# Final RMS norm and output scaling: rows split between the Vector and GpSimd engines, with the closing matmul, activation and store sequences reordered

A Trainium2 kernel in raw Bass, reviewed for correctness before it was run.

## The reference

~~~python
import math
import jax, jax.numpy as jnp
from jax import lax
import numpy as np
D_MODEL = 1024
BATCH = 1
SEQ = 512
DEPTH = 2
DEC_BATCH = 8
DEC_SEQ = 4
PAST_LEN = 256
PAGE_SIZE = 128
N_A = DEPTH // 2
N_B = DEPTH - N_A
MEM_TOKENS = 256
MEM_HEADS = 4
MEM_HEAD_DIM = D_MODEL // 16
MEM_WIDTH = MEM_HEADS * MEM_HEAD_DIM
MIX_WIDTH = D_MODEL - MEM_WIDTH
POOL_WINDOWS = (2, 4, 8, 16)
POOL_GROUPS = len(POOL_WINDOWS)
GROUP_WIDTH = MIX_WIDTH // POOL_GROUPS
POOL_HIST = max(POOL_WINDOWS) - 1
DIFF_HEAD_DIM = 64
DIFF_HEADS = MIX_WIDTH // (2 * DIFF_HEAD_DIM)
DIFF_V_DIM = 2 * DIFF_HEAD_DIM
D_FF = 4 * D_MODEL
ROPE_THETA = 10000.0
Q_BLOCK = 128
RMS_EPS = 1e-6
NEG_INF = -1e30
kernel_name = "yoco_pool_diffattn_mem_decoder_step"
def rmsnorm(x, g):
    xf = x.astype(jnp.float32)
    y = xf * lax.rsqrt(jnp.mean(xf * xf, axis=-1, keepdims=True) + RMS_EPS)
    return (y * g.astype(jnp.float32)).astype(x.dtype)
def rope(x, pos):
    d = x.shape[-1]
    inv = 1.0 / (ROPE_THETA ** (jnp.arange(0, d, 2, dtype=jnp.float32) / d))
    ang = pos.astype(jnp.float32)[:, None] * inv[None, :]
    shape = (1, pos.shape[0]) + (1,) * (x.ndim - 3) + (d,)
    cos = jnp.concatenate([jnp.cos(ang), jnp.cos(ang)], axis=-1).reshape(shape)
    sin = jnp.concatenate([jnp.sin(ang), jnp.sin(ang)], axis=-1).reshape(shape)
    xf = x.astype(jnp.float32)
    rot = jnp.concatenate([-xf[..., d // 2:], xf[..., :d // 2]], axis=-1)
    return (xf * cos + rot * sin).astype(x.dtype)
def multi_scale_pool(u, pos):
    L = u.shape[1]
    c = jnp.cumsum(u.astype(jnp.float32), axis=1)
    outs = []
    for g, w in enumerate(POOL_WINDOWS):
        cg = c[:, :, g]
        prev = jnp.pad(cg, ((0, 0), (w, 0), (0, 0)))[:, :L]
        cnt = jnp.minimum(w, pos + 1).astype(jnp.float32)
        outs.append((cg - prev) / cnt[None, :, None])
    mean = jnp.stack(outs, axis=2)
    return (mean - u.astype(jnp.float32)).astype(u.dtype)
def diff_core(q, k, v, q_pos, k_pos, lam):
    s = jnp.einsum('bqhjd,bkhjd->bhjqk', q, k, preferred_element_type=jnp.float32) * (DIFF_HEAD_DIM ** -0.5)
    mask = k_pos[None, :] <= q_pos[:, None]
    s = jnp.where(mask[None, None, None], s, NEG_INF)
    p = jax.nn.softmax(s, axis=-1)
    a = p[:, :, 0] - lam * p[:, :, 1]
    return jnp.einsum('bhqk,bkhe->bqhe', a.astype(v.dtype), v)
def memory_attention(q, mk, mv):
    s = jnp.einsum('bqhd,bmhd->bhqm', q, mk, preferred_element_type=jnp.float32) * (MEM_HEAD_DIM ** -0.5)
    p = jax.nn.softmax(s, axis=-1)
    return jnp.einsum('bhqm,bmhd->bqhd', p.astype(mv.dtype), mv)
def trunk(x, pos, pool_hist, mem_k, mem_v, past_k, past_v, p):
    B, T, _ = x.shape
    pool_new = []
    k_new = v_new = k_all = v_all = None
    for l in range(DEPTH):
        if l == N_A:
            hk = rmsnorm(x, p['kv_norm'])
            k_new = rope((hk @ p['w_k']).reshape(B, T, DIFF_HEADS, 2, DIFF_HEAD_DIM), pos)
            v_new = (hk @ p['w_v']).reshape(B, T, DIFF_HEADS, DIFF_V_DIM)
            if past_k is None:
                k_all, v_all = k_new, v_new
            else:
                k_all = jnp.concatenate([past_k, k_new], axis=1)
                v_all = jnp.concatenate([past_v, v_new], axis=1)
        h = rmsnorm(x, p['norm1'][l])
        z = h @ p['w_in'][l]
        z_mix, z_mem = z[..., :MIX_WIDTH], z[..., MIX_WIDTH:]
        if l < N_A:
            u = z_mix.reshape(B, T, POOL_GROUPS, GROUP_WIDTH)
            if pool_hist is None:
                ext, pos_ext = u, pos
            else:
                hist = pool_hist[l].reshape(B, POOL_HIST, POOL_GROUPS, GROUP_WIDTH)
                ext = jnp.concatenate([hist, u], axis=1)
                pos_ext = jnp.concatenate([pos[0] - POOL_HIST + jnp.arange(POOL_HIST, dtype=pos.dtype), pos])
            pooled = multi_scale_pool(ext, pos_ext)[:, -T:]
            pool_new.append(ext[:, -POOL_HIST:].reshape(B, POOL_HIST, MIX_WIDTH))
            mix = jnp.einsum('btgc,gcd->btgd', pooled, p['w_pool'][l]).reshape(B, T, MIX_WIDTH) * p['pool_scale'][l]
        else:
            j = l - N_A
            lam_init = 0.8 - 0.6 * math.exp(-0.3 * l)
            lam = (jnp.exp(jnp.sum(p['lambda_q1'][j].astype(jnp.float32) * p['lambda_k1'][j].astype(jnp.float32)))
                   - jnp.exp(jnp.sum(p['lambda_q2'][j].astype(jnp.float32) * p['lambda_k2'][j].astype(jnp.float32)))
                   + lam_init)
            q = rope(z_mix.reshape(B, T, DIFF_HEADS, 2, DIFF_HEAD_DIM), pos)
            k_pos = jnp.arange(k_all.shape[1])
            if past_k is None and T % Q_BLOCK == 0 and T >= Q_BLOCK:
                nblk = T // Q_BLOCK
                qb = q.reshape(B, nblk, Q_BLOCK, DIFF_HEADS, 2, DIFF_HEAD_DIM).transpose(1, 0, 2, 3, 4, 5)
                pb = pos.reshape(nblk, Q_BLOCK)
                ob = lax.map(lambda a: diff_core(a[0], k_all, v_all, a[1], k_pos, lam), (qb, pb))
                o = ob.transpose(1, 0, 2, 3, 4).reshape(B, T, DIFF_HEADS, DIFF_V_DIM)
            else:
                o = diff_core(q, k_all, v_all, pos, k_pos, lam)
            o = rmsnorm(o, p['subln'][j]) * (1.0 - lam_init)
            mix = o.reshape(B, T, MIX_WIDTH)
        mem_out = memory_attention(z_mem.reshape(B, T, MEM_HEADS, MEM_HEAD_DIM), mem_k[l], mem_v[l]).reshape(B, T, MEM_WIDTH)
        x = x + jnp.concatenate([mix, mem_out], axis=-1) @ p['w_out'][l]
        h2 = rmsnorm(x, p['norm2'][l])
        x = x + jnp.square(jax.nn.relu(h2 @ p['w_mlp1'][l])) @ p['w_mlp2'][l]
    y = rmsnorm(x, p['final_norm'])
    return y, jnp.stack(pool_new, axis=0), k_new, v_new
def setup_inputs(seed: int = 0) -> dict:
    key = jax.random.key(seed)
    ks = jax.random.split(key, 32)
    f32 = jnp.float32
    n_pages = PAST_LEN // PAGE_SIZE
    n_used = DEC_BATCH * n_pages
    n_pool = n_used + n_used // 4
    page_table = jax.random.permutation(ks[0], n_pool)[:n_used].reshape(DEC_BATCH, n_pages).astype(jnp.int32)
    nrm = lambda k, s, sc: jax.random.normal(k, s, f32) * sc
    return {
        'x_prompt': nrm(ks[1], (BATCH, SEQ, D_MODEL), 1.0),
        'x_sample': nrm(ks[2], (DEC_BATCH, DEC_SEQ, D_MODEL), 1.0),
        'state_pool': nrm(ks[3], (N_A, DEC_BATCH, POOL_HIST, MIX_WIDTH), 1.0),
        'cache_mem_k': nrm(ks[4], (DEPTH, DEC_BATCH, MEM_TOKENS, MEM_HEADS, MEM_HEAD_DIM), 1.0),
        'cache_mem_v': nrm(ks[5], (DEPTH, DEC_BATCH, MEM_TOKENS, MEM_HEADS, MEM_HEAD_DIM), 1.0),
        'cache_k': nrm(ks[6], (n_pool, PAGE_SIZE, DIFF_HEADS, 2, DIFF_HEAD_DIM), 1.0),
        'cache_v': nrm(ks[7], (n_pool, PAGE_SIZE, DIFF_HEADS, DIFF_V_DIM), 1.0),
        'page_table': page_table,
        'mem_prompt': nrm(ks[8], (BATCH, MEM_TOKENS, D_MODEL), 1.0),
        'norm1': 1.0 + nrm(ks[9], (DEPTH, D_MODEL), 0.05),
        'norm2': 1.0 + nrm(ks[10], (DEPTH, D_MODEL), 0.05),
        'final_norm': 1.0 + nrm(ks[11], (D_MODEL,), 0.05),
        'kv_norm': 1.0 + nrm(ks[12], (D_MODEL,), 0.05),
        'mem_norm': 1.0 + nrm(ks[13], (D_MODEL,), 0.05),
        'w_in': nrm(ks[14], (DEPTH, D_MODEL, D_MODEL), D_MODEL ** -0.5),
        'w_out': nrm(ks[15], (DEPTH, D_MODEL, D_MODEL), D_MODEL ** -0.5),
        'w_mem_k': nrm(ks[16], (DEPTH, D_MODEL, MEM_WIDTH), D_MODEL ** -0.5),
        'w_mem_v': nrm(ks[17], (DEPTH, D_MODEL, MEM_WIDTH), D_MODEL ** -0.5),
        'w_pool': nrm(ks[18], (N_A, POOL_GROUPS, GROUP_WIDTH, GROUP_WIDTH), GROUP_WIDTH ** -0.5),
        'pool_scale': 1.0 + nrm(ks[19], (N_A, MIX_WIDTH), 0.1),
        'w_k': nrm(ks[20], (D_MODEL, MIX_WIDTH), D_MODEL ** -0.5),
        'w_v': nrm(ks[21], (D_MODEL, MIX_WIDTH), D_MODEL ** -0.5),
        'lambda_q1': nrm(ks[22], (N_B, DIFF_HEAD_DIM), 0.1),
        'lambda_k1': nrm(ks[23], (N_B, DIFF_HEAD_DIM), 0.1),
        'lambda_q2': nrm(ks[24], (N_B, DIFF_HEAD_DIM), 0.1),
        'lambda_k2': nrm(ks[25], (N_B, DIFF_HEAD_DIM), 0.1),
        'subln': 1.0 + nrm(ks[26], (N_B, DIFF_V_DIM), 0.05),
        'w_mlp1': nrm(ks[27], (DEPTH, D_MODEL, D_FF), D_MODEL ** -0.5),
        'w_mlp2': nrm(ks[28], (DEPTH, D_FF, D_MODEL), D_FF ** -0.5),
    }
def reference(x_prompt, x_sample, state_pool, cache_mem_k, cache_mem_v, cache_k, cache_v, page_table, mem_prompt,
              norm1, norm2, final_norm, kv_norm, mem_norm, w_in, w_out, w_mem_k, w_mem_v, w_pool, pool_scale,
              w_k, w_v, lambda_q1, lambda_k1, lambda_q2, lambda_k2, subln, w_mlp1, w_mlp2):
    p = dict(norm1=norm1, norm2=norm2, final_norm=final_norm, kv_norm=kv_norm, w_in=w_in, w_out=w_out,
             w_pool=w_pool, pool_scale=pool_scale, w_k=w_k, w_v=w_v, lambda_q1=lambda_q1, lambda_k1=lambda_k1,
             lambda_q2=lambda_q2, lambda_k2=lambda_k2, subln=subln, w_mlp1=w_mlp1, w_mlp2=w_mlp2)
    Bp, Tp, _ = x_prompt.shape
    Bs, Ts, _ = x_sample.shape
    hm = rmsnorm(mem_prompt, mem_norm)
    mem_k_prompt = jnp.einsum('bmd,lde->lbme', hm, w_mem_k).reshape(DEPTH, Bp, MEM_TOKENS, MEM_HEADS, MEM_HEAD_DIM)
    mem_v_prompt = jnp.einsum('bmd,lde->lbme', hm, w_mem_v).reshape(DEPTH, Bp, MEM_TOKENS, MEM_HEADS, MEM_HEAD_DIM)
    pos_p = jnp.arange(Tp, dtype=jnp.int32)
    y_prompt, pool_prompt, k_prompt, v_prompt = trunk(x_prompt, pos_p, None, mem_k_prompt, mem_v_prompt, None, None, p)
    n_pages = page_table.shape[1]
    past_k = cache_k[page_table].reshape(Bs, n_pages * PAGE_SIZE, DIFF_HEADS, 2, DIFF_HEAD_DIM)
    past_v = cache_v[page_table].reshape(Bs, n_pages * PAGE_SIZE, DIFF_HEADS, DIFF_V_DIM)
    pos_s = PAST_LEN + jnp.arange(Ts, dtype=jnp.int32)
    y_sample, pool_sample, k_sample, v_sample = trunk(x_sample, pos_s, state_pool, cache_mem_k, cache_mem_v, past_k, past_v, p)
    return (y_prompt, y_sample, pool_prompt, mem_k_prompt, mem_v_prompt, k_prompt, v_prompt, pool_sample, k_sample, v_sample)
_drawn_inputs = setup_inputs
def setup_inputs(seed=0):
    import zlib
    import numpy as np
    out = dict(_drawn_inputs(seed))
    spreads = {}
    factors = {'lambda_q1': 18.28,
     'lambda_k1': 64.0,
     'lambda_q2': 64.0,
     'lambda_k2': 64.0,
     'subln': 3.684}
    for name, (base, spread) in spreads.items():
        noise = np.random.default_rng([zlib.crc32(name.encode()), seed]).standard_normal(out[name].shape)
        drawn = base * np.exp(spread * noise) if base else spread * noise
        out[name] = __import__('jax').numpy.asarray(drawn.astype(out[name].dtype))
    for name, factor in factors.items():
        out[name] = (out[name] * factor).astype(out[name].dtype)
    return out
~~~

## The kernel before

This version passed the check below.

Parts that the change does not touch are left out, as marked.

~~~python
import concourse.bass as bass
from concourse import mybir
from contextlib import ExitStack
import math
import numpy as np
D = 1024
P = 128
KT = D // P
PROMPT, REQS, STEPS = 512, 8, 4
SAMPLE = REQS * STEPS
TOK = PROMPT + SAMPLE
HALF = TOK // 2
SLOTS = 3
SHIFT = 14.0
PAST, PAGE = 256, 128
PAGES = PAST // PAGE
MEM, MEM_PAIRS, HD = 256, 2, 64
MIXT = 6
HIST = 15
WINDOWS = (2, 4, 8, 16)
EXT = 16 + PROMPT + REQS * (HIST + STEPS)
HEADS = 6
QT = PROMPT // P
SCALE = 64 ** -0.5
EPS = 1e-6
NEG = -1e30
CLAMP, BIG, BIG_END = 1.6e18, 2.0 ** -68, 2.0 ** -8
SUB = 2.0 ** -8
LAM_INIT = 0.8 - 0.6 * math.exp(-0.3)
U_MEM, U_IN0, U_POOL, U_OUT0, U_MLP0 = 0, 8, 16, 22, 30
U_IN1, U_K, U_V, U_OUT1, U_MLP1 = 94, 102, 108, 114, 122
N_UNITS = 186
POOL_COLS = 3 * P
BLOCKS = 4
KQ = KT // 2
SUMS = 6
BANK_A, BANK_B, BANK_C, BANK_D = range(4, 8)
UP_BANK = (BANK_A, BANK_C, BANK_B, BANK_D, BANK_A, BANK_C, BANK_D)
PAIRS, DOWNS, MLP_UNITS, LOOPS = 16, 32, 64, 3
FIRST_DOWN = 2
PLAIN = 2 * FIRST_DOWN
PLAIN_ORDER = (4, 5, 6, 0, 1, 2, 3, 7)
MIXED = PAIRS - FIRST_DOWN
# ... lines 44 to 49 left out
RAW, HL, PS, TS = 4, 2, 2, 4
IN_ORDER = [[6, 7, 4, 5, 3, 1, 2, 0],
            [6, 7, 0, 1, 2, 3, 4, 5]]
POOL_TILES = IN_ORDER[0][2:]
POOL_OUT = [5, 4, 3, 2, 1, 0]
R_MEM, R_IN0, R_MLP0, R_IN1, R_MLP1, R_FINAL = range(6)
G_MEM, G_IN0, G_MLP0, G_IN1, G_KV, G_MLP1, G_FINAL = range(7)
C_GAIN = 0
C_PSCALE = C_GAIN + 7 * KT
C_SUBLN = C_PSCALE + MIXT
C_LAM = C_SUBLN + 1
C_PARAM = C_LAM + 256
GROUP = 40
K_IDENT = 0
K_CAUSAL = K_IDENT + P
K_DMASK = K_CAUSAL + P
K_SEL = K_DMASK + 4 * SAMPLE
K_ROWJ = K_SEL + 2 * GROUP
K_INVW = K_ROWJ + 2
K_TAB = K_INVW + MIXT
K_CONST = K_TAB + MIXT * 16
DECODE_AT = (8, 12, 17, 23)
WEIGHTS_AT = (14, 18)
TURN_BANK = (2, 3, 4, 5, 6, 7)
def attention_items(layer):
    items = [("mem", pr, i) for pr in range(MEM_PAIRS) for i in range(QT)]
    items.insert(1, ("memdec", 0, 0))
    items.insert(5, ("memdec", 1, 0))
    if layer == 1:
        heads = [("diff", h, i) for h in range(HEADS) for i in range(QT)]
        for c in range(REQS // 2):
            heads.insert(DECODE_AT[c], ("decode", c, 0))
        items += heads
    return items
ITEMS = attention_items(0) + attention_items(1)
L0_ITEMS = len(attention_items(0))
EARLY_HEADS = 4
EARLY = QT * EARLY_HEADS
Y_STORES = [(0, 0, 4), (0, 4, 8), (1, 0, 3), (1, 3, 6), (1, 6, 8)]
FIRST_HEAD = 2 * L0_ITEMS
def build(nc, xT, memT, hist, params, consts, ropes, weights, memK, memV, cacheK, cacheV, pages,
          o_y, o_pool, o_memk, o_memv, o_k, o_v, o_pools, o_vs):
    F32, F32R, I32 = mybir.dt.float32, mybir.dt.float32r, mybir.dt.int32
    ALU, ACT, AX = mybir.AluOpType, mybir.ActivationFunctionType, mybir.AxisListType
    ctx = ExitStack()
    with ctx:
        base = nc.sbuf_base
        slab_bytes = 212800
        ctx.enter_context(nc.sbuf_tensor("slab", [P, slab_bytes // 4], F32))
        top = [(base + 31) // 32 * 32]
        end = base + slab_bytes
        def take(n_bytes):
            at = top[0]
            top[0] += (n_bytes + 31) // 32 * 32
# ... lines 104 to 109 left out
        X = new("residual", [P, KT, TOK])
        a_at, b_at = take(8 * KT * TOK), take(8 * KT * TOK)
        A = place("operand_a", [P, 2, KT, TOK], F32R, a_at)
        B = place("operand_b", [P, 2, KT, TOK], F32R, b_at)
        z_at = take(4 * KT * TOK)
        Z = place("projected", [P, KT, TOK], F32, z_at)
# ... lines 116 to 118 left out
        T = place("staging", [P, TS, TOK], F32, t_at)
        sq_at = take(12 * TOK)
        SQ = place("squares", [P, 2, TOK], F32, sq_at)
# ... lines 122 to 162 left out
        O = place("attention_out", [P, 24, P], F32, b_at)
# ... lines 164 to 168 left out
        PT = [T[:, s, 0:512] for s in range(2)]
        ps = ctx.enter_context(nc.psum_tensor("psum", [P, 8, 512], F32))
        ident = con[:, K_IDENT:K_IDENT + P]
        causal = con[:, K_CAUSAL:K_CAUSAL + P]
        def gain(g, k):
            return par[:, C_GAIN + g * KT + k:C_GAIN + g * KT + k + 1]
        epsc, lam_n, gsub, sgn = tiny[:, 0:1], tiny[:, 1:2], tiny[:, 2:3], tiny[:, 3:4]
# ... lines 176 to 184 left out
        NS = MIXT * SAMPLE
        small = [T[:, 2 + i // 2, (i % 2) * NS:(i % 2) * NS + NS] for i in range(4)]
        def sem(name):
            return ctx.enter_context(nc.semaphore(name))
# ... lines 189 to 208 left out
        q_swapped, k_swapped = sem("q_swapped"), sem("k_swapped")
        q_roped, k_roped = sem("q_roped"), sem("k_roped")
        scored, biased, exped = sem("scored"), sem("biased"), sem("exped")
        weighted, turned, copied = sem("weighted"), sem("turned"), sem("copied")
        mixed, drained = sem("mixed"), sem("drained")
        squared, clamped = sem("squared"), sem("clamped")
        new_mixed, new_added = sem("new_mixed"), sem("new_added")
        decode_mixed, decode_copied = sem("decode_mixed"), sem("decode_copied")
        memdec_mixed, memdec_copied = sem("memdec_mixed"), sem("memdec_copied")
        sub_mean = sem("sub_mean")
        sub_root, sub_rms, sub_mm = sem("sub_root"), sem("sub_rms"), sem("sub_mm")
        sub_sample, sample_lo = sem("sub_sample"), sem("sample_lo")
        sub_scaled, sub_turned = sem("sub_scaled"), sem("sub_turned")
        const_ready, mask_ready = sem("const_ready"), sem("mask_ready")
        lam_dot, lam_exp = sem("lam_dot"), sem("lam_exp")
        y_ready = sem("y_ready")
        half_done, half_added, rms_spread = sem("half_done"), sem("half_added"), sem("rms_spread")
        stored = sem("stored")
        tok_raw, tok_hi, tok_lo = sem("tok_raw"), sem("tok_hi"), sem("tok_lo")
        tok_mixed, late_hi, late_lo = sem("tok_mixed"), sem("late_hi"), sem("late_lo")
        up_sum, up_hi, up_lo = sem("up_sum"), sem("up_hi"), sem("up_lo")
        up_done, up_copied, up_read = sem("up_done"), sem("up_copied"), sem("up_read")
        up_joined = sem("up_joined")
        even_done, even_out = sem("even_done"), sem("even_out")
        v_stored, k_stored = sem("v_stored"), sem("k_stored")
        memk_stored, memv_stored = sem("memk_stored"), sem("memv_stored")
        pool_stored, pools_stored = sem("pool_stored"), sem("pools_stored")
        act_order, dve_order, pool_order = sem("act_order"), sem("dve_order"), sem("pool_order")
        lo_of = lambda k: slice(k * P, (k + 1) * P)
        class Order:
            def __init__(self, eng, s):
                self.eng, self.sem, self.n = eng, s, 0
            def step(self, ins):
                self.n += 1
                ins.then_inc(self.sem, 1)
            def settle(self):
                self.eng.wait_ge(self.sem, self.n)
            def chain(self, ins):
# ... lines 247 to 250 left out
        CUT = 2 * P
        STAT_AT = ((0, P), (2 * P, 3 * P, TOK - P))
        def half(hf):
            return slice(CUT, TOK) if hf else slice(0, CUT)
        def half_cols(hf):
            return TOK - CUT if hf else CUT
        def half_stats(hf):
            return rr[:, 3 * hf:3 * hf + len(STAT_AT[hf])]
        def half_rms(hf):
            return ps[:, 4 + hf, 0:half_cols(hf)]
        def unit_cols(u):
# ... lines 262 to 272 left out
        def up_source(q, s):
            s1, s2 = memKT[:, 0].rearrange("p a b -> p (a b)"), memVt[:, 0].rearrange("p a b -> p (a b)")
            return (raw[:, s, 0:D // 2], s1, s2, raw[:, s + 1, 0:D // 2], raw[:, s, D // 2:D], s2,
                    raw[:, s + 1, D // 2:D])[q]
        def up_tokens(h2, q, r, kk):
            first, second = slice(0, HALF), slice(HALF, TOK)
            if q in (0, 1):
# ... lines 280 to 306 left out
        EARLY_DONE = FIRST_HEAD + ITEMS[FIRST_HEAD:].index(("diff", EARLY_HEADS - 1, QT - 1)) + 3
        DEC = [n for n, it in enumerate(ITEMS) if it[0] in ("memdec", "decode")]
        MEMDEC = [n for n, it in enumerate(ITEMS) if it[0] == "memdec"]
        def memdec_rows(n):
            return T[:, n % 2, MEM:2 * MEM]
        DECODE = [n for n, it in enumerate(ITEMS) if it[0] == "decode"]
# ... lines 313 to 316 left out
        def _(sp):
# ... lines 318 to 394 left out
            load_mlp(U_MLP0)
            sp.wait_ge(unit_done, U_MLP0 + pair_unit(PAIRS - 1) + 2)
            load_chunks(DEC[2])
            load_units(U_IN1, U_K)
            load_chunks(DEC[3])
            load_units(U_K, U_K + 3)
            sp.wait_ge(mixed, DEC[3] + 1)
            sp.dma_start(rope[:, :, :], ropes).then_inc(rope_loaded, 16)
            load_units(U_K + 3, U_OUT1 + HL)
            sp.wait_ge(pg_loaded, 16)
            for n in DEC[4:]:
                load_chunks(n)
            load_units(U_OUT1 + HL, U_MLP1)
            load_mlp(U_MLP1)
            for hf, k0, k1 in Y_STORES:
                sp.wait_ge(y_ready, KT * hf + k1)
                sp.dma_start(o_y[:, k0:k1, half(hf)], Z[:, k0:k1, half(hf)]).then_inc(stored, 16)
            sp.wait_ge(stored, 16 * len(Y_STORES))
        @block.tensor
        def _(pe):
            def unit(u, j, act, kts=tuple(range(KT)), cols=TOK, ready=None, base_kt=0, first=False, mid=None, late=None):
                pe.wait_ge(weight_lo, u + 1)
                if not first:
                    pe.wait_ge(unit_out, u - PS + 1)
                n = cols // 2 if cols == TOK else cols
                for q, k in enumerate(kts):
                    if ready:
                        ready(k)
                    if mid and q == len(kts) // 2:
                        mid()
                    if late and q == 3 * len(kts) // 4:
                        late()
                    w = lambda r: split[:, j % HL, r, lo_of(k - base_kt)]
                    for wr, ar in ((0, 0), (0, 1), (1, 0)):
                        for hf in range(cols // n):
# ... lines 430 to 432 left out
                mm.then_inc(unit_done, 1)
            def norm_sum(r, cols=TOK):
                pe.wait_ge(sq_summed, (KT - 1) * (r + 1))
                n = cols // 2 if cols == TOK else cols
# ... lines 437 to 439 left out
                mm.then_inc(norm_mm, 1)
            def final_norm(hf):
                pe.wait_ge(sq_summed, (KT - 1) * (R_FINAL + 1) - 1)
                pe.wait_ge(sq_ready, KT * (R_FINAL + 1) + hf)
# ... lines 444 to 447 left out
                mm.then_inc(norm_mm, 1)
            def final_spread(hf):
                pe.wait_ge(rms_ready, R_FINAL + hf + 1)
                for c, t in enumerate(STAT_AT[hf]):
                    new = c * P
                    skip = half(hf).start + new - t
                    mm = pe.matmul(ps[:, 4 + hf, new:new + P - skip], half_stats(hf)[:, c:c + 1].to_broadcast([P, P]),
                                   ident[:, skip:P], start=True, stop=True)
                mm.then_inc(rms_spread, 1)
            def normed(g):
                return lambda k: pe.wait_ge(norm_lo, KT * g + k + 1)
            def mlp(u0, h2, hidden, g, r, final=False):
                l = int(r == R_MLP1)
                def up_pair(n):
                    pair = pair_index(l, n)
                    for q in range(7):
# ... lines 464 to 478 left out
                            pe.wait_ge(up_read, 3 * pair + 1)
                        if q == 6:
                            pe.wait_ge(up_read, 3 * pair + 2)
                        for kk in range(KQ):
                            if n == FIRST_DOWN and q == 2:
                                pe.wait_ge(tok_lo, KQ * l + kk + 1)
                            for wr, ar in ((0, 0), (0, 1), (1, 0)):
                                mm = pe.matmul(up_bank(UP_BANK[q]), up_split(q)[:, wr, lo_of(kk)],
                                               up_tokens(h2, q, ar, kk),
                                               start=(kk == 0 and wr == 0 and ar == 0),
                                               stop=(kk == KQ - 1 and wr == 1))
                        if q < SUMS:
                            mm.then_inc(up_done, 1)
                        else:
                            mm.then_inc(unit_done, 2)
                def down_rows(d, h, cols, at):
                    c = d // 4
                    for kk in range(KQ):
                        if d % 4 == 0 and h == 0:
                            pe.wait_ge(hid_lo, DOWNS * l + 4 * c + kk + 1)
                        w = lambda wr: split[:, d % HL, wr, h * D // 2 + kk * P:h * D // 2 + (kk + 1) * P]
                        for wr, ar in ((0, 0), (0, 1), (1, 0)):
                            for bank, part in zip(at, cols):
                                mm = pe.matmul(ps[:, bank, 0:part.stop - part.start], w(wr),
                                               hidden[:, ar, 4 * (c % 2) + kk, part],
                                               start=(kk == 0 and wr == 0 and ar == 0),
                                               stop=(kk == KQ - 1 and wr == 1))
                    return mm
                tokens = (slice(0, HALF), slice(HALF, TOK))
                def down(d):
                    pe.wait_ge(weight_lo, u0 + down_unit(d) + 1)
                    if d:
                        pe.wait_ge(even_out, DOWNS * l + d)
                    else:
                        pe.wait_ge(unit_out, u0 + PLAIN)
                    down_rows(d, 0, tokens, (0, 1)).then_inc(even_done, 1)
                    if d:
                        pe.wait_ge(unit_out, u0 + down_unit(d - 1) + 1)
                    if final and d == DOWNS - 1:
                        for hf in range(2):
                            down_rows(d, 1, (half(hf),), (2 + hf,)).then_inc(half_done, 1)
                        for hf in range(2):
                            final_norm(hf)
                            final_spread(hf)
                    else:
                        down_rows(d, 1, tokens, (2, 3)).then_inc(unit_done, 1)
                def up_plain(j):
                    pe.wait_ge(weight_lo, u0 + j + 1)
                    pe.wait_ge(unit_out, u0 + j - PS + 1)
                    for k in PLAIN_ORDER:
                        if j == 0:
                            pe.wait_ge(norm_lo, KT * g + k + 1)
                        if j == 0 and k < KQ:
                            pe.wait_ge(late_lo, KQ * l + k + 1)
                        for wr, ar in ((0, 0), (0, 1), (1, 0)):
                            for hf in range(2):
                                act = hidden[:, ar, KQ + k, 0:HALF] if hf and k < KQ else h2[:, ar, k, tokens[hf]]
                                mm = pe.matmul(ps[:, 2 * (j % PS) + hf, 0:HALF], split[:, j % HL, wr, lo_of(k)], act,
                                               start=(k == PLAIN_ORDER[0] and wr == 0 and ar == 0),
                                               stop=(k == PLAIN_ORDER[-1] and wr == 1))
                    mm.then_inc(unit_done, 1)
                for j in range(PLAIN):
# ... lines 541 to 672 left out
            def memdec_turn(n):
                pe.wait_ge(memdec_copied, MEMDEC.index(n) + 1)
                for pr in range(MEM_PAIRS):
                    mm = pe.transpose(ps[:, 7, MEM + pr * P:MEM + (pr + 1) * P], memdec_rows(n)[:, pr * P:(pr + 1) * P],
                                      ident)
                mm.then_inc(mixed, 1)
            def decode_turn(n):
                pe.wait_ge(decode_copied, DECODE.index(n) + 1)
                for hh in range(3):
                    mm = pe.transpose(ps[:, 7, lo_of(hh)], decode_rows(n)[:, lo_of(hh)], ident)
# ... lines 683 to 713 left out
            def cat_ready(k):
                if k >= 6:
                    pe.wait_ge(cat_lo, 1)
                else:
                    pe.wait_ge(unit_out, U_POOL + POOL_OUT.index(k) + 1)
            pe.wait_ge(const_ready, 1)
            for u in range(8):
# ... lines 721 to 752 left out
            for j, o in enumerate(POOL_OUT):
                pair = o // 3
                kts = [3 * pair + k for k in ((0, 1), (0, 1, 2), (1, 2))[o % 3]]
                pe.wait_ge(mix_lo, max(POOL_TILES.index(k) for k in kts) + 1)
                unit(U_POOL + j, j, A, kts=kts, base_kt=3 * pair)
            for j in range(KT):
# ... lines 759 to 802 left out
            def first_units(u):
# ... lines 804 to 818 left out
                turn_head(4)
                pe.wait_ge(drained, len(ITEMS))
                turn_head(5)
                for h in range(HEADS):
# ... lines 823 to 835 left out
        def _(act):
            own = Order(act, act_order)
            def weight_high(u, s, turn_value, first=False):
# ... lines 839 to 841 left out
                n = unit_cols(u)
                act.activation(split[:, s % HL, 0, 0:n], raw[:, s, 0:n], ACT.Copy).then_inc(weight_hi, 1)
            def high(u):
                if u < N_UNITS:
                    weight_high(u, u % RAW, 16 * (u // RAW + 1), u < HL)
            def norm_high(g, k, src, dst):
                act.activation(dst, src, ACT.Copy, scale=gain(g, k)).then_inc(norm_hi, 1)
            def square(r, k, src, cols):
                if k >= 2 or r:
                    act.wait_ge(sq_summed, (KT - 1) * r + (max(k - 2, 1) if k >= 2 else 0))
                act.activation(SQ[:, k % 2, 0:cols], src, ACT.Square).then_inc(sq_ready, 1)
            def root(r, cols=TOK):
                act.wait_ge(norm_mm, r + 1)
                if r == R_MEM:
# ... lines 856 to 863 left out
            def residual_tokens(u, k, r, dst, raw_tokens):
                act.wait_ge(unit_out, u + 1)
                act.wait_ge(tok_raw, KT * (r == R_MLP1) + k + 1)
                if k < KQ:
                    act.activation(dst[:, 0, k, 0:HALF], T[:, k, 0:HALF], ACT.Copy)
                    act.activation(dst[:, 0, k, HALF:TOK], raw_tokens[:, k, HALF:TOK], ACT.Copy).then_inc(norm_hi, 1)
                else:
                    act.activation(dst[:, 0, k, :], raw_tokens[:, k, :], ACT.Copy).then_inc(norm_hi, 1)
                square(r, k, X[:, k, :], TOK)
            def late_tokens(u0, hidden):
                act.wait_ge(unit_done, u0)
                for k in range(KQ):
                    act.activation(hidden[:, 0, KQ + k, 0:HALF], T[:, k, HALF:TOK], ACT.Copy).then_inc(late_hi, 1)
            def up_high(u0, i, n, q):
                l = int(u0 == U_MLP1)
# ... lines 879 to 887 left out
                if q < SUMS:
                    if l or n > FIRST_DOWN:
                        act.wait_ge(up_done, pair * SUMS + (q + 1 - SUMS))
                    act.activation(up_split(q)[:, 0, :], up_source(q, s), ACT.Copy).then_inc(up_hi, 1)
                else:
                    if n > FIRST_DOWN:
                        act.wait_ge(unit_done, i * 16 + (u0 + pair_unit(n - 1) + 2))
                    act.activation(up_split(q)[:, 0, :], up_source(q, s), ACT.Copy).then_inc(weight_hi, 2)
            def mlp(u0, hidden, r, nr, gs):
                l = int(u0 == U_MLP1)
                def down_high(i, d):
                    u = u0 + down_unit(d)
                    act.wait_ge(raw_loaded[u % RAW], raw_turn(i, u))
                    act.wait_ge(unit_done, i * 16 + (u0 + down_unit(d - 2) + 1))
                    act.activation(split[:, d % HL, 0, :], raw[:, u % RAW, :], ACT.Copy).then_inc(weight_hi, 1)
                def hidden_high(i, n, c):
                    act.wait_ge(unit_out, i * 16 + (u0 + pair_unit(n) + c + 1))
# ... lines 905 to 917 left out
                def step(i, n):
                    more = n < PAIRS - 1
                    down_high(i, 2 * n - 4)
                    act.wait_ge(up_done, i * (4 * SUMS) + (pair_index(l, n) * SUMS + 1))
                    act.activation(up_part[:, 0, :], up_bank(BANK_A), ACT.Copy).then_inc(up_copied, 1)
                    down_high(i, 2 * n - 3)
                    for q in range(SUMS if more else 0):
# ... lines 925 to 935 left out
                for k in range(KQ):
                    act.wait_ge(tok_mixed, KQ * l + k + 1)
                    act.activation(mixed_tokens[:, :, 0, k, :], mixed_raw[:, :, 1, k, :], ACT.Copy).then_inc(tok_hi, 1)
                for j in range(PLAIN):
                    plain(j)
# ... lines 941 to 976 left out
            def items_copy(n):
# ... lines 978 to 983 left out
                if kind == "decode":
                    src = ps[0:SAMPLE, t0, 4 * GROUP:6 * GROUP].rearrange("p (o c) -> p o c", o=2)
                    own.step(act.activation(p_new[0:SAMPLE, 2 * a:2 * a + 2, :], src[:, :, 0:HEADS * STEPS], ACT.Copy))
                act.activation(PT[n % 2][:, 0:cols], ps[:, t0, 0:cols], ACT.Copy).then_inc(copied, 1)
            def items_square(n):
                kind, a, i = ITEMS[n]
# ... lines 990 to 998 left out
            def head_high(h):
                act.wait_ge(sub_turned, h + 1)
                act.activation(A[:, 0, h, 0:PROMPT], ps[:, TURN_BANK[h], :], ACT.Copy, scale=gsub).then_inc(mix_hi, 1)
            def attention(n0, n1):
                items_exp(n0)
                for n in range(n0, n1 + 3):
# ... lines 1005 to 1008 left out
                    if n == n1 + 2:
                        act.wait_ge(mixed, len(ITEMS))
                        act.wait_ge(v_stored, 32)
                        head_high(0)
                    if n - 2 in DECODE:
                        act.wait_ge(decode_mixed, DECODE.index(n - 2) + 1)
                        act.activation(decode_rows(n - 2), ps[:, 7, 0:3 * P], ACT.Copy).then_inc(decode_copied, 1)
                    if n < n1:
                        items_copy(n)
# ... lines 1018 to 1044 left out
            def memory_step(n0, at):
                items_copy(n0 + at)
                if n0 + at - 1 in MEMDEC:
                    n = n0 + at - 1
                    act.wait_ge(memdec_mixed, MEMDEC.index(n) + 1)
                    act.activation(memdec_rows(n), ps[:, 7, 0:MEM], ACT.Copy).then_inc(memdec_copied, 1)
                if at + 2 < L0_ITEMS:
                    items_exp(n0 + at + 2)
            def pool_line(q):
# ... lines 1054 to 1060 left out
                act.wait_ge(unit_out, U_IN0 + q + 3)
                act.activation(ln[:, 16:16 + PROMPT], Z[:, o, 0:PROMPT], ACT.Copy).then_inc(line_ready, 1)
                act.activation(reqs[:, :, 0:HIST], histb[:, o, :, :], ACT.Copy).then_inc(line_ready, 1)
                act.activation(reqs[:, :, HIST:HIST + STEPS],
                               Z[:, o, PROMPT:TOK].rearrange("p (b t) -> p b t", b=REQS), ACT.Copy)\
                   .then_inc(line_ready, 1)
            def pool_high(q):
                act.wait_ge(pooled, q + 1)
                act.activation(A[:, 0, POOL_TILES[q], :], T[:, 2 + q % 2, :], ACT.Copy).then_inc(mix_hi, 1)
            for j in range(KT):
                if j == 2:
# ... lines 1072 to 1102 left out
            act.wait_ge(drained, L0_ITEMS)
            act.activation(B[:, 0, 6:8, :], Z[:, 6:8, :], ACT.Copy).then_inc(cat_hi, 1)
            for j in range(2, MIXT):
                high(U_POOL + j + HL)
# ... lines 1107 to 1130 left out
            for j in range(MIXT + 1):
                if j < MIXT - HL:
                    high(U_V + j + HL)
                if j == 0:
                    act.wait_ge(drained, FIRST_HEAD)
                    act.activation(A[:, 0, 6:8, :], Z[:, 6:8, :], ACT.Copy).then_inc(cat_hi, 1)
                if j >= 1:
                    h = j - 1
# ... lines 1139 to 1155 left out
            head_high(5)
            act.wait_ge(sub_sample, 1)
            act.activation(A[:, 0, 0:MIXT, PROMPT:TOK], Z[:, 0:MIXT, PROMPT:TOK], ACT.Copy, scale=gsub)\
               .then_inc(mix_hi, 1)
            for j in range(KT):
                if j == KQ:
                    act.wait_ge(k_stored, 16)
                if j == KT - 1:
                    late_tokens(U_MLP1, A)
                    high(U_OUT1 + j + HL)
                residual_tokens(U_OUT1 + j, j, R_MLP1, B, B_raw)
                if j < KT - 1:
                    high(U_OUT1 + j + HL)
            mlp(U_MLP1, A, R_MLP1, R_FINAL, [])
            act.wait_ge(sq_summed, (KT - 1) * R_FINAL + KT - 3)
            for hf in range(2):
                act.wait_ge(half_added, hf + 1)
                act.activation(SQ[:, (KT - 1) % 2, half(hf)], X[:, KT - 1, half(hf)], ACT.Square).then_inc(sq_ready, 1)
                act.wait_ge(norm_mm, R_FINAL + hf + 1)
                act.activation(half_stats(hf), ps[:, 6 + hf, 0:len(STAT_AT[hf])], ACT.Sqrt, bias=epsc, scale=1.0 / D)\
                   .then_inc(root_ready, 1)
        @block.vector
        def _(dve):
            own = Order(dve, dve_order)
            def weight_rest(u, s, first=False):
                dve.wait_ge(weight_hi, u + 1)
                n = unit_cols(u)
                dve.tensor_tensor(split[:, s % HL, 1, 0:n], raw[:, s, 0:n], split[:, s % HL, 0, 0:n].bitcast(F32),
                                  ALU.subtract).then_inc(weight_lo, 1)
            def rest(u):
                if u < N_UNITS:
                    weight_rest(u, u % RAW)
            def norm_rest(g, k, src, dst):
                dve.wait_ge(norm_hi, KT * g + k + 1)
                dve.scalar_tensor_tensor(out=dst[1], in0=src, scalar=gain(g, k), in1=dst[0].bitcast(F32),
                                         op0=ALU.mult, op1=ALU.subtract).then_inc(norm_lo, 1)
            def pair_of(op, k, cols=TOK):
                return op[:, 0, k, 0:cols], op[:, 1, k, 0:cols]
            def inverse(r):
                dve.wait_ge(root_ready, r + 1)
# ... lines 1196 to 1202 left out
            def out_units(u0, g, dst, raw_tokens, l, hidden):
                for k in range(KT):
                    if k == KT - 1:
                        for kk in range(KQ):
                            dve.wait_ge(late_hi, KQ * l + kk + 1)
                            dve.tensor_tensor(hidden[:, 1, KQ + kk, 0:HALF], T[:, kk, HALF:TOK],
                                              hidden[:, 0, KQ + kk, 0:HALF].bitcast(F32), ALU.subtract)\
# ... lines 1210 to 1224 left out
                    if k >= KQ:
# ... lines 1226 to 1231 left out
                        dve.tensor_tensor(t4, at[:, 0:HALF], t2, ALU.subtract).then_inc(tok_mixed, 1)
                        dve.wait_ge(tok_mixed, KQ * l + kk + 1)
                    dve.wait_ge(norm_hi, KT * g + k + 1)
                    if k < KQ:
# ... lines 1236 to 1254 left out
            def mlp(u0, r, g, dst):
# ... lines 1256 to 1266 left out
                def add_odd(i, d):
                    k = 2 * (d % 4) + 1
                    dve.wait_ge(unit_done, i * 16 + (u0 + down_unit(d) + 1))
                    dve.tensor_tensor(halves(X[:, k, :]), ps[:, 2:4, 0:HALF], halves(X[:, k, :]), ALU.add)\
                        .then_inc(unit_out, 1)
                def tokens_rest(kk):
                    dve.wait_ge(tok_hi, KQ * l + kk + 1)
                    dve.tensor_tensor(mixed_tokens[:, :, 1, kk, :], mixed_raw[:, :, 1, kk, :],
                                      mixed_tokens[:, :, 0, kk, :].bitcast(F32), ALU.subtract).then_inc(tok_lo, 1)
                def plain(j):
                    if j == PLAIN - 1:
# ... lines 1278 to 1282 left out
                    dve.scalar_tensor_tensor(out=halves(T[:, j % 2, :]), in0=unit_psum(j), scalar=0.0,
                                             in1=halves(rms[:, :]), op0=ALU.max, op1=ALU.mult).then_inc(unit_out, 1)
                    if j + HL < PLAIN:
                        rest(u0 + j + HL)
# ... lines 1287 to 1425 left out
            def means(total, total_big, mean, scratch, keep):
# ... lines 1427 to 1429 left out
                dve.scalar_tensor_tensor(out=mean, in0=scratch, scalar=2.0 ** 36 / P, in1=mean, op0=ALU.mult,
                                         op1=ALU.max).then_inc(sub_mean, 1)
            def head_factors(k0, k1, roots):
                dve.wait_ge(sub_root, roots)
                own.chain(dve.reciprocal(rr2[:, k0:k1], rr[:, k0:k1]))
                dve.tensor_tensor(rr2[:, k0:k1], rr2[:, k0:k1], keep[:, k0:k1], ALU.mult).then_inc(sub_rms, 1)
                dve.wait_ge(sub_rms, roots)
            def scale_head(h):
# ... lines 1438 to 1592 left out
            for j in range(MIXT):
                dve.wait_ge(unit_done, U_K + j + 1)
                dve.tensor_tensor(halves(Kt[:, j, :]), unit_psum(j), halves(rms[:, :]), ALU.mult).then_inc(unit_out, 1)
                rest(U_K + j + HL)
            for j in range(MIXT):
# ... lines 1598 to 1618 left out
            grid = lambda v: v.rearrange("p (h t) -> p h t", h=MIXT)
            dve.wait_ge(drained, len(ITEMS))
            dve.wait_ge(new_added, 1)
            dve.tensor_scalar(grid(small[0]), zs, CLAMP, -CLAMP, ALU.min, ALU.max).then_inc(sub_mean, 1)
# ... lines 1623 to 1643 left out
            head_rest(5)
            dve.wait_ge(mix_hi, 2 * MIXT + 1)
            dve.scalar_tensor_tensor(out=A[:, 1, 0:MIXT, PROMPT:TOK], in0=zs, scalar=gsub,
                                     in1=A[:, 0, 0:MIXT, PROMPT:TOK].bitcast(F32), op0=ALU.mult, op1=ALU.subtract)\
               .then_inc(sample_lo, 1)
            out_units(U_OUT1, G_MLP1, B, B_raw, 1, A)
            mlp(U_MLP1, R_MLP1, None, None)
            last = KT - 1
            def add_half(hf):
                dve.wait_ge(half_done, hf + 1)
                dve.tensor_tensor(X[:, last, half(hf)], ps[:, 2 * (last % PS) + hf, 0:half_cols(hf)], X[:, last, half(hf)],
                                  ALU.add).then_inc(half_added, 1)
            def inverse_half(hf):
                dve.wait_ge(root_ready, R_FINAL + hf + 1)
                dve.reciprocal(half_stats(hf), half_stats(hf)).then_inc(rms_ready, 1)
            def scale_rows(hf, k0, k1):
                dve.wait_ge(rms_spread, hf + 1)
                dve.wait_ge(half_added, hf + 1)
                for k in range(k0, k1):
                    dve.scalar_tensor_tensor(out=Z[:, k, half(hf)], in0=X[:, k, half(hf)], scalar=gain(G_FINAL, k),
                                             in1=half_rms(hf), op0=ALU.mult, op1=ALU.mult).then_inc(y_ready, 1)
            add_half(0)
            inverse_half(0)
            scale_rows(0, 0, 2)
            add_half(1)
            scale_rows(0, 2, 5)
            inverse_half(1)
            scale_rows(0, 5, KT)
            scale_rows(1, 0, KT)
        @block.gpsimd
        def _(pool):
            own = Order(pool, pool_order)
            def sum_squares(r, cols=TOK):
                if r:
                    pool.wait_ge(norm_mm, r)
                for k in range(1, KT - (r == R_FINAL)):
                    pool.wait_ge(sq_ready, KT * r + k + 1)
                    if k >= 2:
                        pool.wait_ge(sq_summed, (KT - 1) * r + k - 1)
                    a = SQ[:, 0, 0:cols] if k == 1 else sq_sum[:, 0:cols]
                    pool.tensor_tensor(sq_sum[:, 0:cols], a, SQ[:, k % 2, 0:cols], ALU.add).then_inc(sq_summed, 1)
            def up_weights(u0, i, n, which):
                l = int(u0 == U_MLP1)
                pair = i * 4 + pair_index(l, n)
# ... lines 1688 to 1824 left out
            pool.wait_ge(v_ready, MIXT)
            pool.dma_start(o_v, Vt[:, :, :]).then_inc(v_stored, 16)
            pool.dma_start(o_vs, Vn[:, :]).then_inc(v_stored, 16)
            pool.wait_ge(k_roped, 1)
            pool.dma_start(o_k, Kt[:, :, :]).then_inc(k_stored, 16)
            for n, (kind, a, i) in enumerate(ITEMS):
                if kind == "diff":
                    k = QT * a + i
                    pool.wait_ge(drained, n + 1)
                    if k >= 2:
                        pool.wait_ge(squared, k - 1)
                    pool.tensor_scalar(SQ[:, 0, k % 2 * P:k % 2 * P + P], O[:, k, :], CLAMP, -CLAMP, ALU.min, ALU.max)\
                        .then_inc(clamped, 1)
            sum_squares(R_MLP1)
            mlp(U_MLP1, A, R_FINAL)
            for s, n in ((memk_stored, 16), (memv_stored, 16), (pool_stored, 16), (pools_stored, 16),
                         (v_stored, 32), (k_stored, 16)):
                pool.wait_ge(s, n)
    return nc
def _units(w):
    k, m = w.shape
    return w.reshape(k // P, P, m // P, P).transpose(2, 1, 0, 3).reshape(m // P, P, k)
def _lanes(v):
    return v.T.reshape(-1, P, v.shape[0]).transpose(1, 0, 2)
def _constants():
    c = np.zeros((P, K_CONST), np.float32)
    c[:, K_IDENT:K_IDENT + P] = np.eye(P)
    c[:, K_CAUSAL:K_CAUSAL + P] = np.where(np.arange(P)[None, :] > np.arange(P)[:, None], NEG, 0.0)
    for row in range(P):
        o, rest = divmod(row, 64)
        h, j, t = rest // 8, rest % 8 // 4, rest % 4
# ... lines 1856 to 1868 left out
def _angles():
    inv = (1.0 / (np.float32(10000.0) ** (np.arange(0, HD, 2, dtype=np.float32) / np.float32(HD)))).astype(np.float32)
    pos = np.concatenate([np.arange(PROMPT), np.tile(PAST + np.arange(STEPS), REQS)]).astype(np.float32)
# ... lines 1872 to 1874 left out
def kernel(x_prompt, x_sample, state_pool, cache_mem_k, cache_mem_v, cache_k, cache_v, page_table, mem_prompt,
# ... lines 1876 to 1920 left out
    args = [nc.dram_tensor(k, v.shape, mybir.dt.from_np(v.dtype), kind="ExternalInput").ap() for k, v in arrays.items()]
    args += [nc.dram_tensor(f"out_{k}", s, mybir.dt.float32, kind="ExternalOutput").ap() for k, s in outs.items()]
# ... lines 1923 to 1937 left out
~~~

## The change

The change shortens the tail of the kernel. Rows 3, 4 and 5 of the final scaling move to GpSimd, which multiplies by the gain early and by the inverse RMS once ScalarE has copied it from PSUM to SBUF. The Vector engine keeps the other five rows. The first half's norm matmul now sits inside the last down projection's second half, and the output stores are regrouped to follow the new row owners.

~~~diff
--- before.py
+++ after.py
@@ -84,9 +84,11 @@
 ITEMS = attention_items(0) + attention_items(1)
 L0_ITEMS = len(attention_items(0))
 EARLY_HEADS = 4
 EARLY = QT * EARLY_HEADS
-Y_STORES = [(0, 0, 4), (0, 4, 8), (1, 0, 3), (1, 3, 6), (1, 6, 8)]
+OWN = (0, 1, 2, 6, 7)
+SHARED = (3, 4, 5)
+Y_STORES = [(0, 0, 3), (0, 3, 6), (0, 6, KT), (1, 0, 3), (1, 3, 6), (1, 6, KT)]
 FIRST_HEAD = 2 * L0_ITEMS
 def build(nc, xT, memT, hist, params, consts, ropes, weights, memK, memV, cacheK, cacheV, pages,
           o_y, o_pool, o_memk, o_memv, o_k, o_v, o_pools, o_vs):
     F32, F32R, I32 = mybir.dt.float32, mybir.dt.float32r, mybir.dt.int32
@@ -220,9 +222,9 @@
         sub_sample, sample_lo = sem("sub_sample"), sem("sample_lo")
         sub_scaled, sub_turned = sem("sub_scaled"), sem("sub_turned")
         const_ready, mask_ready = sem("const_ready"), sem("mask_ready")
         lam_dot, lam_exp = sem("lam_dot"), sem("lam_exp")
-        y_ready = sem("y_ready")
+        y_ready, y_pool, rms_copied = sem("y_ready"), sem("y_pool"), sem("rms_copied")
         half_done, half_added, rms_spread = sem("half_done"), sem("half_added"), sem("rms_spread")
         stored = sem("stored")
         tok_raw, tok_hi, tok_lo = sem("tok_raw"), sem("tok_hi"), sem("tok_lo")
         tok_mixed, late_hi, late_lo = sem("tok_mixed"), sem("late_hi"), sem("late_lo")
@@ -406,9 +408,12 @@
                 load_chunks(n)
             load_units(U_OUT1 + HL, U_MLP1)
             load_mlp(U_MLP1)
             for hf, k0, k1 in Y_STORES:
-                sp.wait_ge(y_ready, KT * hf + k1)
+                if k0 in OWN:
+                    sp.wait_ge(y_ready, len(OWN) * hf + OWN.index(k1 - 1) + 1)
+                else:
+                    sp.wait_ge(y_pool, hf + 1)
                 sp.dma_start(o_y[:, k0:k1, half(hf)], Z[:, k0:k1, half(hf)]).then_inc(stored, 16)
             sp.wait_ge(stored, 16 * len(Y_STORES))
         @block.tensor
         def _(pe):
@@ -490,11 +495,13 @@
                         if q < SUMS:
                             mm.then_inc(up_done, 1)
                         else:
                             mm.then_inc(unit_done, 2)
-                def down_rows(d, h, cols, at):
+                def down_rows(d, h, cols, at, mid=None):
                     c = d // 4
                     for kk in range(KQ):
+                        if mid and kk == KQ - 1:
+                            mid()
                         if d % 4 == 0 and h == 0:
                             pe.wait_ge(hid_lo, DOWNS * l + 4 * c + kk + 1)
                         w = lambda wr: split[:, d % HL, wr, h * D // 2 + kk * P:h * D // 2 + (kk + 1) * P]
                         for wr, ar in ((0, 0), (0, 1), (1, 0)):
@@ -514,13 +521,13 @@
                     down_rows(d, 0, tokens, (0, 1)).then_inc(even_done, 1)
                     if d:
                         pe.wait_ge(unit_out, u0 + down_unit(d - 1) + 1)
                     if final and d == DOWNS - 1:
-                        for hf in range(2):
-                            down_rows(d, 1, (half(hf),), (2 + hf,)).then_inc(half_done, 1)
-                        for hf in range(2):
-                            final_norm(hf)
-                            final_spread(hf)
+                        down_rows(d, 1, (half(0),), (2,)).then_inc(half_done, 1)
+                        down_rows(d, 1, (half(1),), (3,), mid=lambda: final_norm(0)).then_inc(half_done, 1)
+                        final_spread(0)
+                        final_norm(1)
+                        final_spread(1)
                     else:
                         down_rows(d, 1, tokens, (2, 3)).then_inc(unit_done, 1)
                 def up_plain(j):
                     pe.wait_ge(weight_lo, u0 + j + 1)
@@ -1167,14 +1174,24 @@
                 if j < KT - 1:
                     high(U_OUT1 + j + HL)
             mlp(U_MLP1, A, R_MLP1, R_FINAL, [])
             act.wait_ge(sq_summed, (KT - 1) * R_FINAL + KT - 3)
-            for hf in range(2):
+            def square_half(hf):
                 act.wait_ge(half_added, hf + 1)
                 act.activation(SQ[:, (KT - 1) % 2, half(hf)], X[:, KT - 1, half(hf)], ACT.Square).then_inc(sq_ready, 1)
+            def root_half(hf):
                 act.wait_ge(norm_mm, R_FINAL + hf + 1)
                 act.activation(half_stats(hf), ps[:, 6 + hf, 0:len(STAT_AT[hf])], ACT.Sqrt, bias=epsc, scale=1.0 / D)\
                    .then_inc(root_ready, 1)
+            def rms_half(hf):
+                act.wait_ge(rms_spread, hf + 1)
+                act.activation(rms[:, half(hf)], half_rms(hf), ACT.Copy).then_inc(rms_copied, 1)
+            square_half(0)
+            root_half(0)
+            square_half(1)
+            rms_half(0)
+            root_half(1)
+            rms_half(1)
         @block.vector
         def _(dve):
             own = Order(dve, dve_order)
             def weight_rest(u, s, first=False):
@@ -1655,22 +1672,21 @@
                                   ALU.add).then_inc(half_added, 1)
             def inverse_half(hf):
                 dve.wait_ge(root_ready, R_FINAL + hf + 1)
                 dve.reciprocal(half_stats(hf), half_stats(hf)).then_inc(rms_ready, 1)
-            def scale_rows(hf, k0, k1):
+            def scale_rows(hf, q0, q1):
                 dve.wait_ge(rms_spread, hf + 1)
                 dve.wait_ge(half_added, hf + 1)
-                for k in range(k0, k1):
+                for k in OWN[q0:q1]:
                     dve.scalar_tensor_tensor(out=Z[:, k, half(hf)], in0=X[:, k, half(hf)], scalar=gain(G_FINAL, k),
                                              in1=half_rms(hf), op0=ALU.mult, op1=ALU.mult).then_inc(y_ready, 1)
             add_half(0)
             inverse_half(0)
-            scale_rows(0, 0, 2)
             add_half(1)
-            scale_rows(0, 2, 5)
+            scale_rows(0, 0, 4)
             inverse_half(1)
-            scale_rows(0, 5, KT)
-            scale_rows(1, 0, KT)
+            scale_rows(0, 4, 5)
+            scale_rows(1, 0, 5)
         @block.gpsimd
         def _(pool):
             own = Order(pool, pool_order)
             def sum_squares(r, cols=TOK):
@@ -1836,8 +1852,16 @@
                     pool.tensor_scalar(SQ[:, 0, k % 2 * P:k % 2 * P + P], O[:, k, :], CLAMP, -CLAMP, ALU.min, ALU.max)\
                         .then_inc(clamped, 1)
             sum_squares(R_MLP1)
             mlp(U_MLP1, A, R_FINAL)
+            for k in SHARED:
+                own.step(pool.tensor_scalar(Z[:, k, :], X[:, k, :], gain(G_FINAL, k), None, ALU.mult))
+            own.settle()
+            for hf in range(2):
+                pool.wait_ge(rms_copied, hf + 1)
+                for k in SHARED:
+                    ins = pool.tensor_tensor(Z[:, k, half(hf)], Z[:, k, half(hf)], rms[:, half(hf)], ALU.mult)
+                ins.then_inc(y_pool, 1)
             for s, n in ((memk_stored, 16), (memv_stored, 16), (pool_stored, 16), (pools_stored, 16),
                          (v_stored, 32), (k_stored, 16)):
                 pool.wait_ge(s, n)
     return nc
~~~

## The check

The check is the build for the chip, then a run in the instruction-level simulator with its race detector on. The run must end, and the outputs must be finite and agree with the reference within bounds. The ways it can end:

A. it passes
B. a data race: two accesses to the same memory (SBUF, PSUM or DRAM) that nothing orders, a PSUM bank conflict among them
C. a semaphore race: a wait that different increments can meet, or an increment or clear that is not ordered with a wait and can change what the wait sees
D. deadlock or hang: instructions wait on each other for ever, whether the build finds the cycle, the simulator stops, or the run times out
E. NaN or inf turns up in an output or on the way
F. wrong values: finite, but they differ from the reference by more than the check allows
G. a read of memory that was never written or still holds another tile's data, or an access out of bounds
H. the build refuses the kernel: no space, an operand or instruction that the hardware rules do not allow, or a check of the builder such as low-precision accumulation
I. the chip stops the program with an error

## The review, before the run

**PSUM banks 4 and 5 (least trusted).** `final_spread(hf)` writes `ps[:, 4 + hf, ...]` and increments `rms_spread`. There are now two readers.
- VectorE reads it in `scale_rows`, as `in1=half_rms(hf)`, after `dve.wait_ge(rms_spread, hf + 1)`.
- ScalarE reads it in the new `rms_half`, `act.activation(rms[:, half(hf)], half_rms(hf), ACT.Copy)`, after `act.wait_ge(rms_spread, hf + 1)`.

Both are released by the same increment, and neither waits for the other. `rms_copied` is awaited only by GpSimd, and `y_ready` only by the store queue.

They also overlap in time. After `add_half(1)`, VectorE runs four 256-column operations on bank 4. ScalarE runs one 288-column square from the same point and then copies bank 4. Half 1 repeats this on bank 5.

All 128 partitions are read, so every quadrant is shared. The Trainium skill's "PSUM — Partial Sum Buffer" page counts a ScalarE read beside a VectorE read of one bank and quadrant as a collision that returns wrong data. The old tail had one reader per spread bank. A detector that treats only pairs with a write as conflicts would let this through.

**Other banks, safe.** Bank 2 is read after `half_done` 1 and bank 3 after `half_done` 2. Banks 6 and 7 are read only by `root_half`, after `norm_mm` 6 and 7. `final_norm(0)` runs inside the bank 3 accumulation but writes bank 6, so it does not clear bank 3's written-bits.

**Deadlock, none found.**
- `final_norm(0)` needs `sq_summed` 41 and `sq_ready` 48. The latter needs `half_added` 1, which needs `half_done` 1, already issued before the second `down_rows`.
- `inverse_half(0)` needs `root_ready` 6, which follows `norm_mm` 6.
- `add_half(1)` needs `half_done` 2, and PE reaches that without VectorE's next step.
- `square_half(1)` gives `sq_ready` 49 for `final_norm(1)`.
- `rms_half(0)` needs `rms_spread` 1, which PE issues before `final_norm(1)`. No cycle closes.

**Store counts, safe.** `y_ready` rises 5 per half. The waits are 3 and 5, then 8 and 10, matching rows 0–2 and 6–7. `y_pool` is 1, then 2. Six stores give 96 on `stored`, matching `16 * len(Y_STORES)`.

**GpSimd reads of X, safe on the visible code.** `sum_squares(R_FINAL)` waits for `sq_ready` through row 6. ScalarE squares rows 3–5 after VectorE's adds, so the final values are ordered transitively. The call sits in omitted lines, but the `R_FINAL` argument to the GpSimd `mlp` points to it.

**Early Z writes.** GpSimd may now write Z while PE is in the last `down_rows`. PE then reads `split` and A, not Z. Any earlier use of Z's bytes ended before the last `even_done`.

**GpSimd dependence on itself, safe.** Three `own.step` calls and `own.settle()` order the gain multiply before the in-place `tensor_tensor`. Only the third multiply increments `y_pool`. That relies on in-order completion, as the paired ScalarE copies in `residual_tokens` already do.

**rms, safe.** Its earlier VectorE readers precede `inverse_half`, hence `final_spread`, hence the ScalarE write. The columns 0:256 and 256:544 are both filled. The last chunk of half 1 has skip 96 and covers columns 256:288 of the bank.

**Store against the next half, safe.** The store of `Z[:, 3:6, half(0)]` and the multiply into `half(1)` touch disjoint columns. The old code overlapped stores and writes the same way.

**Operands and numerics, safe.** GpSimd touches only SBUF. `tensor_scalar` takes one per-partition gain and no second scalar. The product order, X times gain times rms, is unchanged.

Every suspicion closes on a line except the two unordered readers of banks 4 and 5.

Chances: A 0.43, B 0.47, C 0.02, D 0.02, E 0.01, F 0.02, G 0.01, H 0.01, I 0.01.

Forecast: B

## The result

The version failed with a data race.

~~~text
PsumBankConflict: PSUM bank conflict (core 0): DVE READ(psum) and the earlier Activation READ(psum) both use PSUM bank 4, partitions 0-31, and nothing orders them: the earlier instruction is Activation instruction #867 and engine DVE is only synchronized with Activation instructions through #865. Two engines may not access one 2048-byte PSUM bank within the same 32-partition quadrant at the same time, reads included and whether or not their bytes overlap (here partitions 0-127 on Activation and 0-127 on DVE): the bank is one single-ported RAM per partition and the hardware does not arbitrate. On trn2 the NEFF runs to completion and NRT reports TRAINIUM_NC_ERROR_TYPE_PSUM_COLLISION (NRT_EXEC_COMPLETED_WITH_ERR, code 1004), a colliding read can return corrupted data and a colliding Activation or DVE write is mostly dropped; measured for every pairing of a PE write, an Activation read or write and a DVE read or write in one block, clean across quadrants and across banks. Order the two with a semaphore wait, or put them on different banks. (neuron-cc's scheduler fences such pairs, in a pass concourse does not run; Tile serializes the accesses to each PSUM bank.)
Prior Instruction I-12888 : ACT Activation wait:S[rms_spread]>=1 out=[dt.float32@inv_rms_58_set:[[544, 128], [1, 256]]] in=[dt.float32@psum_set+2048:[[4096, 128], [1, 256]], 0, 1, 0] func=ActivationFunctionType.Copy  update:S[rms_copied]++1
Current Instruction I-15125 : DVE TensorScalarPtr wait:S[half_added]>=1 out=[dt.float32@projected_52_set:[[4352, 128], [1, 256]]] in=[dt.float32@residual_49_set:[[4352, 128], [1, 256]], dt.float32@params_63_set+48:[[319, 128], [1, 1]], dt.float32@psum_set+2048:[[4096, 128], [1, 256]]] op0=AluOpType.mult reverse0=False op1=AluOpType.mult reverse1=False apply_transpose=False is_tensor_scalar_addr=False is_scalar_tensor_tensor=True is_tensor_tensor_scan=False negate_second_output=False  update:S[y_ready]++1
~~~

## The repair

A later version passed the same check. Against the failing version:

~~~diff
--- before.py
+++ after.py
@@ -1668,23 +1668,23 @@
             last = KT - 1
             def add_half(hf):
                 dve.wait_ge(half_done, hf + 1)
                 dve.tensor_tensor(X[:, last, half(hf)], ps[:, 2 * (last % PS) + hf, 0:half_cols(hf)], X[:, last, half(hf)],
                                   ALU.add).then_inc(half_added, 1)
             def inverse_half(hf):
                 dve.wait_ge(root_ready, R_FINAL + hf + 1)
                 dve.reciprocal(half_stats(hf), half_stats(hf)).then_inc(rms_ready, 1)
             def scale_rows(hf, q0, q1):
-                dve.wait_ge(rms_spread, hf + 1)
+                dve.wait_ge(rms_copied, hf + 1)
                 dve.wait_ge(half_added, hf + 1)
                 for k in OWN[q0:q1]:
                     dve.scalar_tensor_tensor(out=Z[:, k, half(hf)], in0=X[:, k, half(hf)], scalar=gain(G_FINAL, k),
-                                             in1=half_rms(hf), op0=ALU.mult, op1=ALU.mult).then_inc(y_ready, 1)
+                                             in1=rms[:, half(hf)], op0=ALU.mult, op1=ALU.mult).then_inc(y_ready, 1)
             add_half(0)
             inverse_half(0)
             add_half(1)
             scale_rows(0, 0, 4)
             inverse_half(1)
             scale_rows(0, 4, 5)
             scale_rows(1, 0, 5)
         @block.gpsimd
         def _(pool):
~~~

## Which parts matter

Each of these was run through the same check:

- only the part of the repair at lines 1677 to 1677 (from `dve.wait_ge(rms_spread, hf + 1)`) of the failing version: passed the check
- only the part of the repair at lines 1681 to 1681 (from `in1=half_rms(hf), op0=ALU.mult, op1=ALU.mult).then_inc(y_ready, 1)`) of the failing version: failed with a data race ("RaceCondition: Single-core race (core 0) / READ(inv_rms_58) without proper synchronization with prior op WRITE(inv_rms_58) which is Activation instruction #867, but this READ is only synchronized with Activation instructions through #865. / Prior Instruction I-12888 : ACT Activation wait:S[rms_spread]>=1 out=[dt.float32@inv_rms_58_set:[[544, 128], [1, 256]]] in=[dt.float32@psum_set+2048:[[4096, 128], [1, 256]], 0, 1, 0] func=ActivationFunctionType.Copy  update:S[rms_copied]++1")

## Why

The change gives each spread bank a second reader. `final_spread(hf)` writes `ps[:, 4 + hf, ...]` and increments `rms_spread`. VectorE already read that bank in `scale_rows`, through `in1=half_rms(hf)` behind `dve.wait_ge(rms_spread, hf + 1)`. The new `rms_half` makes ScalarE read it too, behind `act.wait_ge(rms_spread, hf + 1)`. One increment releases both engines. In the failing version `rms_copied` is awaited only by GpSimd, so nothing tells VectorE that the copy is done before its first read of the bank. For half 0, only the last row, after `inverse_half(1)`, is ordered behind the copy, through `root_ready`.

The message fits half 0. The ScalarE instruction waits for `S[rms_spread]>=1` and updates `S[rms_copied]`, so it is `rms_half(0)`. The VectorE instruction reads `params_63_set+48`. The gain offset is 6 * 8 + k, so k = 0, the first row of `scale_rows(0, 0, 4)`. Both read `psum_set+2048`, and 2048 / 512 is bank 4, over all 128 partitions.

The numbers show what VectorE knew. ScalarE issues `square_half(0)`, `root_half(0)`, `square_half(1)`, `rms_half(0)`, one activation each. If `rms_half(0)` is #867, then `root_half(0)` is #865. VectorE knows about #865 because `inverse_half(0)` waits on `root_ready`. Nothing it has waited for covers #866 or #867.

Either engine may therefore reach bank 4 first. The tool calls ScalarE's read the earlier one, but no wait enforces that.

The repair changes two lines, and the partial runs separate them.

- `dve.wait_ge(rms_copied, hf + 1)` alone passes. VectorE still reads bank 4 or 5 from PSUM, but only after ScalarE's copy of that half has finished. The wait still covers the spread, since ScalarE waited for `rms_spread` before copying. This is a cure: both reads remain and now have an order.
- `in1=rms[:, half(hf)]` alone fails. It takes VectorE off the bank, so that conflict is not what is reported. VectorE then reads `inv_rms_58` while still waiting for `rms_spread` and `half_added` but not for `rms_copied`, and the tool reports a read unordered against the write by the same instruction #867. With the new wait this line is safe, but it is not needed to pass.

The new wait closes no cycle, because the failing version already puts `add_half(1)` before every `scale_rows`. On ScalarE, `rms_half(0)` stands behind `square_half(1)`, which waits for `half_added` 2 from `add_half(1)`. The version before the change ran `scale_rows(0, 0, 2)` ahead of `add_half(1)`. With this wait, that VectorE order would close a cycle with the new ScalarE order (not run).

The rest of the change has no part in the fault. The `OWN` and `SHARED` split, the regrouped stores, the `mid` hook that moves `final_norm(0)`, and the GpSimd multiplies all stay as they were in the version that passes with the one-line wait.

Some things are not settled. The message names only bank 4. Half 1 has the same pattern on bank 5 by the code, but no run shows it reported. The relative times of the two reads are not printed either, nor is the cost of the later VectorE start.

## On a chip

Yes, if the two reads overlap in time. The Trainium skill's "PSUM — Partial Sum Buffer" page reports that ScalarE and VectorE reads of one bank and quadrant, run so as to overlap, raised the collision error on every execute and mostly returned wrong data, while the program ran to its end with status 1004. That these two instructions would overlap on a chip was not measured; the code only shows that nothing prevents it.

## The review in hindsight

The review named the fault, the place and the letter. The deciding step was to list every reader of banks 4 and 5 after `rms_half` appeared, and to ask what orders one reader against the other: "Both are released by the same increment, and neither waits for the other." It then followed `rms_copied` to its only waiter, GpSimd, and `y_ready` to the store queue, which closed off the increments that the two reads themselves give. It also noted that the old tail had a single reader per bank, which explains why the earlier version had no such conflict. Its line "They also overlap in time" went further than the evidence: neither the code nor the message shows the two reads overlapping.

Its remaining doubt, A at 0.43, was whether the detector counts two reads as a conflict. The code could not answer that; the tool message does, with "reads included". The paths it marked safe hold up: the version with only the VectorE wait replaced passes with the store counts, GpSimd ordering and `rms` reuse unchanged, and it ends although the new wait adds a dependence of VectorE on ScalarE.

## What to carry to other kernels

When work is split across engines, list every engine that reads each PSUM bank, not only those that write it. Two readers on different engines released by the same producer's semaphore are not ordered against each other by it, and on one bank and quadrant two such reads already conflict. If one engine copies the bank to SBUF, making the other wait for that copy orders the two reads; check that the new wait closes no cycle. Redirecting the other engine's operand to the copy without moving the wait leaves a read that is not ordered after the copy's write.
